# A change to a kernel

A Trainium2 kernel in Tile. Each change is traced through the code before it is run; then its result is given, and at the end why.

## The inputs

From the reference program:

~~~python
D_MODEL = 1024
BATCH = 1
SEQ = 2048
DEPTH = 1
D_MIX = D_MODEL
HEAD_DIM = 64
D_CONV = D_MIX // 4
CONV_GROUPS = D_CONV // HEAD_DIM
D_SGU = D_MIX // 4
SGU_HEADS = D_SGU // HEAD_DIM
D_SB = D_MIX - D_CONV - D_SGU
SB_HEADS = D_SB // HEAD_DIM
D_IN = 2 * D_CONV + 2 * D_SGU + 3 * D_SB
CONV_K = 31
CHUNK = 128
Q_BLOCK = 128
FFN_CONV_K = 3
D_FF = ((8 * D_MODEL // 3 + 127) // 128) * 128
EPS = 1e-6
kernel_name = "hybrid_conv_sgu_stickbreak_block"
_first_inputs = setup_inputs
_narrow_inputs = setup_inputs
~~~

The reference program's inputs, by name, type and shape:

~~~text
x: float32 [1, 2048, 1024]
g_mix: float32 [1, 1024]
w_in: float32 [1, 1024, 2560]
conv_w: float32 [1, 31, 256]
conv_b: float32 [1, 256]
conv_ln_g: float32 [1, 256]
conv_ln_b: float32 [1, 256]
sgu_ln_g: float32 [1, 256]
sgu_ln_b: float32 [1, 256]
sgu_w: float32 [1, 4, 128, 128]
sgu_b: float32 [1, 4, 128]
g_out: float32 [1, 1024]
w_out: float32 [1, 1024, 1024]
g_ffn: float32 [1, 1024]
w_up: float32 [1, 1024, 5632]
ffn_conv_w: float32 [1, 3, 5632]
ffn_conv_b: float32 [1, 5632]
w_down: float32 [1, 2816, 1024]
g_final: float32 [1024]
~~~

## The kernel

This version passes the check below. Parts that the changes do not touch are left out, as marked.

~~~python
from contextlib import ExitStack
import concourse.bass as bass
import concourse.tile as tile
from concourse import mybir
from concourse.masks import make_identity
from concourse._compat import with_exitstack
F32 = mybir.dt.float32
F32R = mybir.dt.float32r
AF = mybir.ActivationFunctionType
ALU = mybir.AluOpType
PSUM = bass.MemoryType.PSUM
DRAM = bass.MemoryType.DRAM
P = 128
EPS = 1e-6
NEG = -1.0e30
# ... lines 16 to 39 left out
):
    nc = tc.nc
    V, G, A, T = nc.vector, nc.gpsimd, nc.scalar, nc.tensor
    S, D = x.shape[1], x.shape[2]
    KD = D // P
    HALF = S // 2
    NTH = HALF // P
    CONV_K = conv_w.shape[1]
    HALO = CONV_K - 1
    D_FF = w_down.shape[1]
    NF = D_FF // P
    NPAIR = 4
    NKB = S // P
    NQ = S // 512
    KH = KD // 2
    xt = x[0].rearrange("(n p) d -> n p d", p=P)
    ot = out[0].rearrange("(n p) d -> n p d", p=P)
    w_in_r = w_in[0].rearrange("(k p) c -> p k c", p=P)
    w_up_r = w_up[0].rearrange("(k p) c -> p k c", p=P)
    w_out_r = w_out[0].rearrange("(k p) c -> k p c", p=P)
    w_down_r = w_down[0].rearrange("(k p) c -> k p c", p=P)
    cpool = ctx.enter_context(tc.tile_pool(name="cpool", bufs=1))
    dpool = ctx.enter_context(tc.tile_pool(name="dpool", bufs=1, space=DRAM))
    qh_d = dpool.tile([NPAIR, P, S], F32R, tag="qh_d", name="qh_d")
    ql_d = dpool.tile([NPAIR, P, S], F32R, tag="ql_d", name="ql_d")
# ... lines 65 to 128 stand in the diff
    convb_c = vec1[:, 24:26]
    convw_c = vec1[:, 26:88]
    sgub_c = vec1[:, 88:92]
    def rstd(dst, ms, tmp):
        V.tensor_scalar(tmp, ms, EPS, None, op0=ALU.add)
        G.tensor_tensor(dst, tmp, mhalf[:, : ms.shape[-1]], op=ALU.pow)
    def mm3(ps, lh, ll, rh, rl, start, stop):
        T.matmul(ps, lh, rh, start=start, stop=False)
        T.matmul(ps, lh, rl, start=False, stop=False)
        T.matmul(ps, ll, rh, start=False, stop=stop)
    def split_pool(hi, lo, src):
        A.copy(hi, src)
        G.tensor_tensor(lo, src, hi, op=ALU.subtract)
    cl, cr = ExitStack(), ExitStack()
    def pool(stack, name, bufs, side="left", space=None):
        kw = {"space": space} if space is not None else {}
        return stack.enter_context(tc.tile_pool(name=name, bufs=bufs, side=side, **kw))
    gp = pool(cl, "gp", 1)
    ep = pool(cl, "ep", 2)
    bp = pool(cl, "bp", 4)
    sp = pool(cl, "sp", 4)
# ... lines 150 to 164 stand in the diff
        wsr = bp.tile([P, 4, P], F32, tag="b4", name="wsr")
        nc.sync.dma_start(wsr, sgu_w[0].rearrange("h t s -> t h s"))
        wsm = bp.tile([P, 4, P], F32, tag="b4", name="wsm")
        for h in range(4):
            G.affine_select(
# ... lines 170 to 176 stand in the diff
        V.tensor_tensor(
            wst_l.rearrange("p h t -> p (h t)"), pt,
            wst_h.rearrange("p h t -> p (h t)"), op=ALU.subtract,
        )
    def load_x(hf, ch):
        hs = []
        for j in range(4):
            xi = xp.tile([P, D], F32, tag="xi", name="xi")
            nc.sync.dma_start(xi, xt[hf * NTH + ch * 4 + j])
            hs.append(xi)
        return hs
    def norm_x(hs):
        for xi in hs:
            junk = bp.tile([P, D], F32, tag="b4", name="junk")
            ms = sp.tile([P, 1], F32, tag="ms", name="ms")
            A.activation(junk, xi, AF.Square, scale=1.0 / 32.0, accum_out=ms)
            tm = sp.tile([P, 1], F32, tag="tm", name="tm")
# ... lines 194 to 196 left out
    def transpose_x(hs):
        hi = hp.tile([P, KD, 512], F32R, tag="hTh", name="hTh")
        lo = hp.tile([P, KD, 512], F32R, tag="hTl", name="hTl")
        for k in range(KD):
            pt = tp.tile([P, 512], F32, tag="tp", name="ptn")
# ... lines 202 to 222 left out
    def proj_t(w, ct, h):
        ps = pj.tile([P, 512], F32, tag="pj", name="pjt")
        cs = slice(ct * P, (ct + 1) * P)
# ... lines 226 to 231 left out
    def proj_d(w, h, jj):
        ps = pj.tile([P, 512], F32, tag="pj", name="pjd")
        ts_ = slice(jj * P, (jj + 1) * P)
# ... lines 235 to 241 left out
    def layernorm(dst, src, gb, bb):
        mv = sp.tile([P, 4, 2], F32, tag="mv", name="mv")
        for j in range(4):
            st = sp.tile([P, 6], F32, tag="st", name="st")
            V.bn_stats(st, src[:, j, :])
            V.bn_aggr(mv[:, j, :], st)
        tm = sp.tile([P, 4], F32, tag="tm4", name="tm4")
# ... lines 249 to 258 left out
        G.tensor_tensor(
            dst, dst, bb.unsqueeze(1).to_broadcast([P, 4, 256]), op=ALU.add
        )
    def branch_rms(y):
        ms = sp.tile([P, 4], F32, tag="ms4", name="ms4")
        for j in range(4):
            jk = bp.tile([P, 256], F32, tag="jk", name="jk", bufs=1)
            A.activation(
                jk, y[:, j, :], AF.Square, scale=1.0 / 16.0, accum_out=ms[:, j : j + 1]
            )
        tm = sp.tile([P, 4], F32, tag="tm4", name="tm4b")
        rs = sp.tile([P, 4], F32, tag="rs4", name="rs4b")
        rstd(rs, ms, tm)
        for j in range(4):
# ... lines 273 to 279 stand in the diff
                )
            row = row0 + t
            yh = ep.tile([P, 512], F32R, tag="eh", name="yh")
            yl = ep.tile([P, 512], F32R, tag="el", name="yl")
            A.mul(yh, pt, gout_c[:, row : row + 1])
            V.scalar_tensor_tensor(
                yl, pt, gout_c[:, row : row + 1], yh, op0=ALU.mult, op1=ALU.subtract
            )
            dma32(yh_d[row, :, tok0 : tok0 + 512], yh)
            dma32(yl_d[row, :, tok0 : tok0 + 512], yl)
    def conv_steps(cvs):
        for t in range(2):
            cv = gp.tile([P, HALF], F32, tag="cv", name="cv", bufs=2)
            cvs.append(cv)
            V.tensor_scalar(
                cv, glu[:, t, 0:HALF], convw_c[:, t : t + 1], convb_c[:, t : t + 1],
                op0=ALU.mult, op1=ALU.add,
            )
            yield
            for kk in range(1, CONV_K):
                V.scalar_tensor_tensor(
                    cv, glu[:, t, kk : kk + HALF],
                    convw_c[:, 2 * kk + t : 2 * kk + t + 1], cv,
                    op0=ALU.mult, op1=ALU.add,
                )
                yield
    def advance(gen, n):
        for _ in range(n):
            next(gen, None)
# ... lines 309 to 315 stand in the diff
                    T.transpose(
                        pt[:, jj, t * P : (t + 1) * P], cvs[t][:, j * P : (j + 1) * P],
                        ident,
                    )
            A.copy(xc[:, 2 * j2 : 2 * j2 + 2, :], pt)
        ya = bp.tile([P, 4, 256], F32, tag="b4", name="ya")
        layernorm(ya, xc, clng, clnb)
# ... lines 323 to 329 stand in the diff
        vh = bp.tile([P, 4, 4, 64], F32R, tag="b4", name="vh")
        vl = bp.tile([P, 4, 4, 64], F32R, tag="b4", name="vl")
        vnv = vn.rearrange("p n (h d) -> p h n d", h=4)
        split_pool(vh, vl, vnv)
        return vh, vl
    def branch_b_tail(uv, vh, vl, hf, q4):
        pm = mp.tile([P, 4, 4, 64], F32, tag="mp", name="pm")
        for h in range(4):
            mm3(pm[:, h], wst_h[:, h, :], wst_l[:, h, :], vh[:, h], vl[:, h], True, True)
        yb = bp.tile([P, 4, 256], F32, tag="b4", name="yb")
        for h in range(4):
            hs_ = slice(h * 64, (h + 1) * 64)
            V.scalar_tensor_tensor(
                yb[:, :, hs_], pm[:, h], sgub_c[:, h : h + 1], uv[:, :, hs_],
# ... lines 344 to 358 stand in the diff
                pg = proj_t(w, 2 + t, hT[ch])
                sg = ep.tile([P, 512], F32, tag="sg", name="sg", bufs=1)
                A.activation(sg, pg, AF.Sigmoid)
                pv = proj_t(w, t, hT[ch])
                V.tensor_tensor(
# ... lines 364 to 371 stand in the diff
        uvs = []
        for q4 in range(2):
            uv = bp.tile([P, 4, 512], F32, tag="uv", name="uv", bufs=2)
            for j in range(4):
# ... lines 376 to 381 stand in the diff
            for ct in range(NPAIR):
                for ch in range(2):
                    ps = proj_t(w, ct, hT[ch])
                    eh = ep.tile([P, 512], F32R, tag="eh", name="eh")
                    el = ep.tile([P, 512], F32R, tag="el", name="el")
                    A.copy(eh, ps)
                    V.tensor_tensor(el, ps, eh, op=ALU.subtract)
# ... lines 389 to 400 stand in the diff
            if hf == 0 and j == 2:
                xs = load_x(1, 0)
                norm_x(xs)
            if hf == 0 and j == 4:
                nxt.append(transpose_x(xs))
                xs = load_x(1, 1)
                norm_x(xs)
            ps = proj_d(w, hT[j // 4], j % 4)
            vt = ep.tile([P, NPAIR, 4, 64], F32R, tag="vt", name="vt", bufs=2)
            psv = ps.rearrange("p (a b d) -> p a b d", a=NPAIR, b=2)
            A.copy(vt[:, :, 0:4:3, :], psv)
            for b in range(2):
                V.tensor_tensor(
                    vt[:, :, 1 + b, :], psv[:, :, b, :], vt[:, :, 3 * b, :],
# ... lines 415 to 426 stand in the diff
    ap_ = pool(cr, "ap", 1, "right")
    tp2 = pool(cr, "tp2", 3, "right")
    zp = pool(cr, "zp", 2, "right", space=PSUM)
    atp = pool(cr, "atp", 2, "right", space=PSUM)
# ... lines 431 to 437 stand in the diff
    otp = pool(cl, "otp", 2, space=PSUM)
    gffn_b = wo.tile([P, D], F32, tag="gffn_b", name="gffn_b")
    wo_h, wo_l = [], []
    def load_wo(f):
        raw = xo.tile([P, D], F32, tag="xo", name="rawo")
        nc.sync.dma_start(raw, w_out_r[f])
        wh = wo.tile([P, D], F32R, tag=f"woh{f}", name=f"woh{f}")
        wl = wo.tile([P, D], F32R, tag=f"wol{f}", name=f"wol{f}")
        split_pool(wh, wl, raw)
        wo_h.append(wh)
        wo_l.append(wl)
    def store_blocks(n, he, ho):
        dst = hc_d[n // NTH, :, (n % NTH) // 2]
        b11, b21 = he[:, 0:512], he[:, 512:1024]
        b12, b22 = ho[:, 0:512], ho[:, 512:1024]
        nc.sync.dma_start(dst[0], b11)
        nc.sync.dma_start(dst[1], b21)
        nc.sync.dma_start(dst[2], b22)
        t3 = xo.tile([P, 512], F32, tag="t3", name="t3", bufs=1)
        G.tensor_tensor(t3, b22, b12, op=ALU.subtract)
        G.tensor_tensor(b12, b12, b11, op=ALU.subtract)
        G.tensor_tensor(b22, b22, b12, op=ALU.subtract)
        G.tensor_tensor(b21, b21, b22, op=ALU.subtract)
        nc.sync.dma_start(dst[3], b22)
# ... lines 462 to 519 stand in the diff
        qB = kv.tile([P, 512], F32R, tag="qB", name="qB")
        dma32(qA[0:64], qh_d[pr, 0:64, t_s])
        dma32(qA[64:128], ql_d[pr, 0:64, t_s])
        dma32(qB[0:64], ql_d[pr, 64:128, t_s])
        dma32(qB[64:128], qh_d[pr, 64:128, t_s])
        return qA, qB
    def load_kv(kc, pr):
        k_s = slice(kc * 512, (kc + 1) * 512)
        kA = kv.tile([P, 512], F32R, tag="kA", name="kA")
        kB = kv.tile([P, 512], F32R, tag="kB", name="kB")
        kL = kv.tile([P, 512], F32R, tag="kL", name="kL")
        vv = kv.tile([P, 4, 256], F32R, tag="vv", name="vv")
        dma32(kA[0:64], kh_d[pr, 0:64, k_s])
# ... lines 533 to 543 left out
    class Pair:
        def __init__(self, qs, pr):
            self.qs, self.pr = qs, pr
            self.q = load_q(qs, pr)
            self.carry = {}
            self.kv = {}
            self.po = None
    def front(p, kc, hd, j):
        if kc not in p.kv:
            p.kv[kc] = load_kv(kc, p.pr)
        kt, kL = p.kv[kc][hd], p.kv[kc][2]
        qt = p.q[hd]
        diag = kc == p.qs
        hr = slice(64 * hd, 64 * hd + 64)
# ... lines 558 to 564 stand in the diff
        om = ap_.tile([P, 513], F32, tag="om", name="om", bufs=10)
        be = ap_.tile([P, 512], F32, tag="be", name="be", bufs=10)
        A.activation(om[:, :w_], pz[:, :w_], AF.Sigmoid, scale=-0.125)
        A.activation(be[:, :w_], pz[:, :w_], AF.Sigmoid, scale=0.125)
        if diag:
            V.memset(om[:, w_ : w_ + 1], 1.0)
            init = 1.0
        else:
            init = p.carry[hd, j]
            V.tensor_copy(om[:, w_ : w_ + 1], init)
        V.tensor_tensor_scan(
            om[:, 0:w_][:, ::-1], om[:, 0:w_][:, ::-1], be[:, 0:w_][:, ::-1],
            initial=init, op0=ALU.mult, op1=ALU.bypass,
# ... lines 578 to 581 left out
    def transpose_a(p, kc, hd, b, a4):
        j0 = b if kc == p.qs else 0
        c_ = slice(j0 * P, 512)
        pt = atp.tile([P, 512], F32, tag="atp", name="pat")
# ... lines 586 to 594 left out
    def times_v(p, kc, hd, b, ah, al, c_):
# ... lines 596 to 599 left out
        first = kc == p.qs and b == 0
        T.matmul(po[:, c_], vb, ah[:, c_], start=first, stop=False)
        T.matmul(po[:, c_], vb, al[:, c_], start=False, stop=kc == 0 and b == 3)
    def finish_pair(p, sq):
        pr = p.pr
        yp = tp2.tile([P, 512], F32, tag="tmp", name="yp", bufs=2)
        tmp = tp2.tile([P, 512], F32, tag="tmp", name="tmp", bufs=2)
        for hd in range(2):
            hr = slice(64 * hd, 64 * hd + 64)
            other = slice(64 * (1 - hd), 64 * (1 - hd) + 64)
            A.copy(tmp[hr], p.po[hd][other])
            V.tensor_tensor(yp[hr], p.po[hd][hr], tmp[hr], op=ALU.add)
        ych = yc.tile([P, 512], F32R, tag="ych", name="ych")
        ycl = yc.tile([P, 512], F32R, tag="ycl", name="ycl")
# ... lines 614 to 625 stand in the diff
            T.matmul(
                pq[:, j : j + 1], sq[:, j * P : (j + 1) * P], ones, start=True, stop=True
            )
        rc = yb_.tile([P, 4], F32, tag="rc", name="rc")
        rct = yb_.tile([P, 4], F32, tag="rct", name="rct")
        V.tensor_scalar(rct, pq[:, :4], 1.0 / 512.0, EPS, op0=ALU.mult, op1=ALU.add)
        G.tensor_tensor(rc, rct, mhalf[:, :4], op=ALU.pow)
        return rc
    units = [
        (qs, pr, kc, hd)
        for qs in range(NQ)
        for pr in range(NPAIR)
        for kc in range(qs, -1, -1)
# ... lines 639 to 650 stand in the diff
            qs, pr, kc, hd = units[u]
            if (qs, pr) not in pairs:
                pairs[qs, pr] = Pair(qs, pr)
            a4s.setdefault(u, []).append(front(pairs[qs, pr], kc, hd, j))
            if s_ == 0:
# ... lines 656 to 661 stand in the diff
            parts_t[u, b] = transpose_a(pairs[qs, pr], kc, hd, b, a4s[u])
        if 0 <= s_ - LAG_V < 4 * NU:
            u, b = divmod(s_ - LAG_V, 4)
            qs, pr, kc, hd = units[u]
            p = pairs[qs, pr]
            times_v(p, kc, hd, b, *parts_t.pop((u, b)))
# ... lines 668 to 685 stand in the diff
    wu = pool(cr, "wu", 8, "right")
    r3 = pool(cr, "r3", 2, "right")
    sm = pool(cr, "sm", 6, "right")
    s3 = pool(cr, "s3", 2, "right")
    halo = s3.tile([P, 2 * NF, 2], F32, tag="halo", name="halo", bufs=1)
    def small(dt=F32, nm="sm"):
        return sm.tile([P, 512], dt, tag="sm", name=nm)
    def raw_tile(i):
        return r3.tile([P, D], F32, tag=f"raw{i}", name=f"raw{i}")
    def v4(t):
        return t.rearrange("p (k c) -> p k c", k=4)
    def w_parts(src, nm):
        hi = wu.tile([P, KH, P], F32R, tag="wuh", name=f"wh{nm}")
        lo = wu.tile([P, KH, P], F32R, tag="wul", name=f"wl{nm}")
        split_pool(hi, lo, src)
        return hi, lo
    def up_weights(f):
        raw = []
        for s_ in range(2):
            r_ = raw_tile(s_).rearrange("p (k c) -> p k c", k=KD)
            c0 = s_ * D_FF + f * P
            nc.sync.dma_start(r_, w_up_r[:, :, c0 : c0 + P])
            raw.append(r_)
        a11, a12 = raw[0][:, 0:KH, :], raw[0][:, KH:KD, :]
        a21, a22 = raw[1][:, 0:KH, :], raw[1][:, KH:KD, :]
        s1, s2 = v4(small(nm="s1")), v4(small(nm="s2"))
        V.tensor_tensor(s1, a21, a22, op=ALU.add)
        V.tensor_tensor(s2, s1, a11, op=ALU.subtract)
        yield w_parts(a11, "11")
        yield w_parts(a12, "12")
        V.tensor_tensor(a12, a12, s2, op=ALU.subtract)
        yield w_parts(a12, "4")
        yield w_parts(s2, "2")
        V.tensor_tensor(a11, a11, a21, op=ALU.subtract)
# ... lines 720 to 725 stand in the diff
    cl.close()
    cl = ExitStack()
    th = pool(cl, "th", 56)
    wk = pool(cl, "wk", 8)
    ups = pool(cl, "ups", 8, space=PSUM)
    def bank(nm):
# ... lines 732 to 744 stand in the diff
                for j in range(4):
                    T.transpose(
                        pt[:, j * P : (j + 1) * P], st[j][:, k * P : (k + 1) * P], ident
                    )
                hi, lo = t_tile("thh"), t_tile("thl")
                A.copy(hi, pt)
                V.tensor_tensor(lo, pt, hi, op=ALU.subtract)
                parts.append((hi, lo))
            yield parts
    def add(dst, ps, other):
        V.tensor_tensor(dst, ps, other, op=ALU.add)
        return dst
    def token_view(t, c):
        return t.rearrange("p (j c t) -> p j c t", c=2, t=P)[:, :, c, :]
    def up_quad(hf, f, parts, blocks, hook):
        us = []
        for s_ in range(2):
            u = wk.tile([P, 2 + HALF], F32, tag="wk", name=f"u{s_}")
# ... lines 763 to 770 left out
        def prod(i):
            ps = bank("prod")
# ... lines 773 to 791 left out
        for s_ in range(2):
# ... lines 793 to 795 left out
            t_ = wk.tile([P, 2 + HALF], F32, tag="wk", name=f"t{s_}")[:, :HALF]
# ... lines 797 to 800 left out
            for j in (1, 0):
                V.scalar_tensor_tensor(
                    t_, u[:, j : j + HALF], cw(j), t_, op0=ALU.mult, op1=ALU.add
                )
            gv.append(t_)
        A.activation(gv[0], gv[0], AF.Silu)
        V.tensor_tensor(gv[1], gv[0], gv[1], op=ALU.mult)
        return gv[1]
    PRODUCTS = [
        (0, "11", ((0, 0), (0, 1), (1, 0), (1, 1))),
        (1, "21", ((0, 0),)),
        (6, "22", ((0, 1),)),
        (5, "3", ((1, 0), (1, 1))),
        (3, "1", ((0, 1), (1, 1))),
# ... lines 815 to 856 stand in the diff
            if t_ is not None:
                dst.append(t_)
    def act_parts(hf, sb, m):
# ... lines 860 to 866 stand in the diff
                    "f p t -> p f t"
                ),
            )
            hi = wu.tile([P, KH, P], F32R, tag="wuh", name="sah")[:, :n, :]
            lo = wu.tile([P, KH, P], F32R, tag="wul", name="sal")[:, :n, :]
            A.copy(hi, ar)
# ... lines 873 to 879 stand in the diff
            if i >= len(hblk):
                take(hgen, hblk, i + 1 - len(hblk))
            return hblk[i]
        d_gen, d_w = down_weights(PRODUCTS[0][1]), []
        order = [r_ * NFH + f for f in range(NFH) for r_ in range(2)]
        e = None
        for qi, f in enumerate(order):
            nxt = []
            if qi + 1 < NF:
                gen = up_weights(order[qi + 1])
                hook = lambda: take(gen, nxt, 1)
# ... lines 891 to 899 left out
            f0 = f - NFH
# ... lines 901 to 903 left out
            d_ = wk.tile([P, 2 + HALF], F32, tag="wk", name="d_")
# ... lines 905 to 917 left out
            a_ = wk.tile([P, 2 + HALF], F32, tag="wk", name="acc")[:, :D]
# ... lines 919 to 923 left out
        for si, (pi, m) in enumerate(steps):
            if m == 0:
# ... lines 926 to 928 left out
                else:
# ... lines 930 to 932 left out
                    if hf == 0:
                        hgen = h_blocks(1)
                        up_gen = up_weights(0)
            sb, _, outs = PRODUCTS[pi]
# ... lines 937 to 941 left out
            ps = bank("pd")
# ... lines 943 to 955 left out
            for r_ in range(2):
                n = 2 * m + r_
                ms = s3.tile([P, 2], F32, tag="ms", name="msf")
                for c_ in range(2):
                    A.activation(
                        small(nm="jkf"), acc[n][:, c_ * 512 : (c_ + 1) * 512], AF.Square,
                        scale=1.0 / 32.0, accum_out=ms[:, c_ : c_ + 1],
                    )
                tm = s3.tile([P, 1], F32, tag="tm", name="tmf")
# ... lines 965 to 981 left out
def kernel(**inputs):
# ... lines 983 to 988 left out
    arrays, args = {}, []
    for name in _INS:
        a = _np.ascontiguousarray(inputs[name])
        arrays[f"in_{name}_dram"] = a
        args.append(
            nc.dram_tensor(
                f"in_{name}_dram", a.shape, _mybir.dt.from_np(a.dtype), kind="ExternalInput"
            ).ap()
        )
# ... lines 998 to 1004 stand in the diff
    return got[0]
~~~

## The check

Each version is built for the chip and then run in the instruction-level simulator with its race detector on. The run must end, and the outputs must be finite and agree with the reference within bounds. A version can fail by a data race, a semaphore race, a deadlock, NaN or inf, wrong values, a read of memory that it has not written, or a refusal by the build. The simulator fills memory that was never written with NaN and refuses most reads of bytes that still belong to an earlier tile. Tile gives a tile its slot at its first write; tiles of one tag take their slots in the order in which the code first writes them, while other ready work may be reordered; a deadlock over slots is found when the kernel is built.

## Change 1, to the kernel above

~~~diff
--- before.py
+++ after.py
@@ -65,64 +65,22 @@
     kh_d = dpool.tile([NPAIR, P, S], F32R, tag="kh_d", name="kh_d")
     kl_d = dpool.tile([NPAIR, P, S], F32R, tag="kl_d", name="kl_d")
     v_d = dpool.tile([NKB, P, NPAIR * 256], F32R, tag="v_d", name="v_d")
-    yh_d = dpool.tile([4, P, S], F32R, tag="yh_d", name="yh_d")
-    yl_d = dpool.tile([4, P, S], F32R, tag="yl_d", name="yl_d")
+    yh_d = dpool.tile([8, P, S], F32R, tag="yh_d", name="yh_d")
+    yl_d = dpool.tile([8, P, S], F32R, tag="yl_d", name="yl_d")
     x1_d = dpool.tile([NKB, P, D], F32, tag="x1_d", name="x1_d")
     NFH = NF // 2
     s_d = dpool.tile([2, 7, NFH, P, 512], F32, tag="s_d", name="s_d")
+    wd_d = dpool.tile([4, P, NFH, 512], F32, tag="wd_d", name="wd_d")
     hc_d = dpool.tile([2, 7, 4, P, 512], F32, tag="hc_d", name="hc_d")
     def dma32(dst, src):
         nc.sync.dma_start(dst.bitcast(F32), src.bitcast(F32))
     ident = cpool.tile([P, P], F32, tag="ident", name="ident")
-    make_identity(nc, ident)
     ident_r = cpool.tile([P, P], F32R, tag="ident_r", name="ident_r")
-    V.tensor_copy(ident_r, ident)
     mask_r = cpool.tile([P, P], F32R, tag="mask_r", name="mask_r")
     mhalf = cpool.tile([P, 16], F32, tag="mhalf", name="mhalf")
-    V.memset(mhalf, -0.5)
     ones = cpool.tile([P, 1], F32, tag="ones", name="ones")
-    V.memset(ones, 1.0)
     vec1 = cpool.tile([P, 92], F32, tag="vec1", name="vec1")
     vec2 = cpool.tile([P, 176], F32, tag="vec2", name="vec2")
-    rffn = cpool.tile([P, NKB], F32, tag="rffn", name="rffn")
-    with tc.tile_pool(name="ini", bufs=1) as ini, tc.tile_pool(
-        name="inips", bufs=2, space=PSUM
-    ) as inips:
-        mf = ini.tile([P, P], F32, tag="mf", name="mf")
-        V.memset(mf, NEG)
-        m2 = ini.tile([P, P], F32, tag="m2", name="m2")
-        G.affine_select(
-            out=m2, in_=mf, pattern=[[1, P]], compare_op=ALU.is_ge,
-            fill=0.0, base=0, channel_multiplier=-1,
-        )
-        V.tensor_copy(mask_r, m2)
-        r1 = ini.tile([92, P], F32, tag="r1", name="r1")
-        for row, src in (
-            (0, g_mix), (8, g_ffn), (16, g_out), (24, conv_b),
-        ):
-            n = src.shape[1] // P
-            nc.sync.dma_start(r1[row : row + n], src[0].rearrange("(k p) -> k p", p=P))
-        nc.sync.dma_start(r1[26:88], conv_w[0].rearrange("k (t p) -> (k t) p", p=P))
-        nc.sync.dma_start(r1[88:92], sgu_b[0])
-        pt = inips.tile([P, 512], F32, tag="ip", name="pt1")
-        T.transpose(pt[:, :92], r1, ident[:92, :92])
-        V.tensor_copy(vec1, pt[:, :92])
-        for h in range(2):
-            r2 = ini.tile([88, P], F32, tag="r2", name=f"r2_{h}")
-            if h == 0:
-                nc.sync.dma_start(
-                    r2, ffn_conv_w[0, 0:2].rearrange("j (c p) -> (j c) p", p=P)
-                )
-            else:
-                nc.sync.dma_start(
-                    r2[:44], ffn_conv_w[0, 2].rearrange("(c p) -> c p", p=P)
-                )
-                nc.sync.dma_start(
-                    r2[44:88], ffn_conv_b[0].rearrange("(c p) -> c p", p=P)
-                )
-            pt = inips.tile([P, 512], F32, tag="ip", name=f"pt2_{h}")
-            T.transpose(pt[:, :88], r2, ident[:88, :88])
-            V.tensor_copy(vec2[:, 88 * h : 88 * h + 88], pt[:, :88])
     gmix_c = vec1[:, 0:8]
     gffn_c = vec1[:, 8:16]
     gout_c = vec1[:, 16:24]
@@ -150,15 +108,55 @@
     xp = pool(cl, "xp", 4)
     tp = pool(cl, "tp", 2, space=PSUM)
     mp = pool(cl, "mp", 1, space=PSUM)
+    bt = pool(cl, "bt", 1, space=PSUM)
     hp = pool(cr, "hp", 2, "right")
     wp = pool(cr, "wp", 5, "right")
     rp = pool(cr, "rp", 2, "right")
-    pj = pool(cr, "pj", 4, "right", space=PSUM)
+    pj = pool(cr, "pj", 3, "right", space=PSUM)
     wst_h = gp.tile([P, 4, P], F32R, tag="wst_h", name="wst_h")
     wst_l = gp.tile([P, 4, P], F32R, tag="wst_l", name="wst_l")
     glu = gp.tile([P, 2, HALO + HALF], F32, tag="glu", name="glu")
     lnc = [gp.tile([P, 256], F32, tag=f"ln{n}", name=f"ln{n}") for n in range(4)]
     clng, clnb, slng, slnb = lnc
+    def constants():
+        make_identity(nc, ident)
+        V.tensor_copy(ident_r, ident)
+        V.memset(mhalf, -0.5)
+        V.memset(ones, 1.0)
+        mf = bp.tile([P, P], F32, tag="b4", name="mf")
+        V.memset(mf, NEG)
+        m2 = bp.tile([P, P], F32, tag="b4", name="m2")
+        G.affine_select(
+            out=m2, in_=mf, pattern=[[1, P]], compare_op=ALU.is_ge,
+            fill=0.0, base=0, channel_multiplier=-1,
+        )
+        V.tensor_copy(mask_r, m2)
+        r1 = bp.tile([92, P], F32, tag="b4", name="r1")
+        for row, src in ((0, g_mix), (8, g_ffn), (16, g_out), (24, conv_b)):
+            n = src.shape[1] // P
+            nc.sync.dma_start(r1[row : row + n], src[0].rearrange("(k p) -> k p", p=P))
+        nc.sync.dma_start(r1[26:88], conv_w[0].rearrange("k (t p) -> (k t) p", p=P))
+        nc.sync.dma_start(r1[88:92], sgu_b[0])
+        pt = bt.tile([P, 512], F32, tag="bt", name="pt1")
+        T.transpose(pt[:, :92], r1, ident[:92, :92])
+        V.tensor_copy(vec1, pt[:, :92])
+    def ffn_constants():
+        for h in range(2):
+            r_ = bp.tile([88, P], F32, tag="b4", name="r_")
+            if h == 0:
+                nc.sync.dma_start(
+                    r_, ffn_conv_w[0, 0:2].rearrange("j (c p) -> (j c) p", p=P)
+                )
+            else:
+                nc.sync.dma_start(
+                    r_[:44], ffn_conv_w[0, 2].rearrange("(c p) -> c p", p=P)
+                )
+                nc.sync.dma_start(
+                    r_[44:88], ffn_conv_b[0].rearrange("(c p) -> c p", p=P)
+                )
+            pt = bt.tile([P, 512], F32, tag="bt", name="pt2")
+            T.transpose(pt[:, :88], r_, ident[:88, :88])
+            V.tensor_copy(vec2[:, 88 * h : 88 * h + 88], pt[:, :88])
     def branch_constants():
         for t_, src in zip(lnc, (conv_ln_g, conv_ln_b, sgu_ln_g, sgu_ln_b)):
             nc.sync.dma_start(t_, src[0].partition_broadcast(P))
@@ -170,7 +168,7 @@
                 out=wsm[:, h, :], in_=wsr[:, h, :], pattern=[[-1, P]],
                 compare_op=ALU.is_ge, fill=0.0, base=0, channel_multiplier=1,
             )
-        pt = tp.tile([P, 512], F32, tag="tp", name="ptw")
+        pt = bt.tile([P, 512], F32, tag="bt", name="ptw")
         for h in range(4):
             T.transpose(pt[:, h * P : (h + 1) * P], wsm[:, h, :], ident)
         A.copy(wst_h.rearrange("p h t -> p (h t)"), pt)
@@ -273,7 +271,7 @@
             V.tensor_scalar(y[:, j, :], y[:, j, :], rs[:, j : j + 1], None, op0=ALU.mult)
     def store_t(src, row0, tok0):
         for t in range(2):
-            pt = tp.tile([P, 512], F32, tag="tp", name="pst")
+            pt = bt.tile([P, 512], F32, tag="bt", name="pst")
             for j in range(4):
                 T.transpose(
                     pt[:, j * P : (j + 1) * P], src[:, j, t * P : (t + 1) * P], ident
@@ -309,7 +307,7 @@
     def branch_a_tail(cvs, hf, q4):
         xc = bp.tile([P, 4, 256], F32, tag="b4", name="xc")
         for j2 in range(2):
-            pt = tp.tile([P, 2, 256], F32, tag="tp", name="pta")
+            pt = bt.tile([P, 2, 256], F32, tag="bt", name="pta")
             for jj in range(2):
                 j = q4 * 4 + j2 * 2 + jj
                 for t in range(2):
@@ -323,7 +321,7 @@
         A.activation(xc, ya, AF.Sigmoid)
         G.tensor_tensor(ya, ya, xc, op=ALU.mult)
         branch_rms(ya)
-        store_t(ya, 0, hf * HALF + q4 * 512)
+        return lambda: store_t(ya, 0, hf * HALF + q4 * 512)
     def branch_b_norm(uv):
         vn = uv[:, :, 256:512]
         layernorm(vn, vn, slng, slnb)
@@ -344,15 +342,43 @@
                 op0=ALU.add, op1=ALU.mult,
             )
         branch_rms(yb)
-        store_t(yb, 2, hf * HALF + q4 * 512)
+        return lambda: store_t(yb, 2, hf * HALF + q4 * 512)
+    def down_blocks():
+        for f in range(NFH):
+            r0 = xp.tile([P, D], F32, tag="xi", name="wd0")
+            r1 = xp.tile([P, D], F32, tag="xi", name="wd1")
+            nc.sync.dma_start(r0, w_down_r[f])
+            nc.sync.dma_start(r1, w_down_r[NFH + f])
+            b11, b12, b21, b22 = r0[:, 0:512], r0[:, 512:D], r1[:, 0:512], r1[:, 512:D]
+            t3 = xp.tile([P, D], F32, tag="xi", name="wd3")[:, 0:512]
+            G.tensor_tensor(t3, b22, b12, op=ALU.subtract)
+            G.tensor_tensor(b12, b12, b11, op=ALU.subtract)
+            G.tensor_tensor(b22, b22, b12, op=ALU.subtract)
+            G.tensor_tensor(b21, b21, b22, op=ALU.subtract)
+            for i, t_ in enumerate((b12, b22, t3, b21)):
+                nc.sync.dma_start(wd_d[i, :, f, :], t_)
+            yield
+    xs = load_x(0, 0)
+    constants()
     V.memset(glu[:, :, 0:HALO], 0.0)
-    xs = load_x(0, 0)
     norm_x(xs)
     hT = [transpose_x(xs)]
     w = load_w(0)
     xs = load_x(0, 1)
     norm_x(xs)
     hT.append(transpose_x(xs))
+    wd_gen = down_blocks()
+    later = []
+    def after(n, fn):
+        later.append([n, fn])
+    def tick():
+        for e in list(later):
+            e[0] -= 1
+            if e[0] <= 0:
+                later.remove(e)
+                e[1]()
+    def put_off_store(fn, n):
+        after(n, fn)
     for hf in range(2):
         for ch in range(2):
             for t in range(2):
@@ -364,8 +390,10 @@
                     glu[:, t, HALO + ch * 512 : HALO + (ch + 1) * 512], pv, sg,
                     op=ALU.mult,
                 )
+                tick()
         if hf == 0:
             branch_constants()
+            ffn_constants()
         cvs = []
         conv = conv_steps(cvs)
         w = load_w(512)
@@ -376,6 +404,7 @@
                 ps = proj_d(w, hT[q4], j)
                 A.activation(uv[:, j, :], ps, AF.Gelu)
                 advance(conv, 2)
+                tick()
             uvs.append((uv, *branch_b_norm(uv)))
         for c0, hd, ld in ((1536, kh_d, kl_d), (1024, qh_d, ql_d)):
             w = load_w(c0)
@@ -389,12 +418,12 @@
                     t0 = hf * HALF + ch * 512
                     dma32(hd[ct, :, t0 : t0 + 512], eh)
                     dma32(ld[ct, :, t0 : t0 + 512], el)
-                    advance(conv, 3)
+                    advance(conv, 2 if c0 == 1536 else 3)
+                    if hf == 0 and ch == 1:
+                        advance(wd_gen, 2 if ct < 2 else 1)
+                    tick()
                     if c0 == 1536 and ct in (0, 2) and ch == 1:
-                        branch_b_tail(*uvs[ct // 2], hf, ct // 2)
-        advance(conv, 62)
-        if hf == 0:
-            V.tensor_copy(glu[:, :, 0:HALO], glu[:, :, HALF : HALF + HALO])
+                        after(3, branch_b_tail(*uvs[ct // 2], hf, ct // 2))
         w = load_w(2048)
         nxt = []
         for j in range(NTH):
@@ -415,12 +444,20 @@
                     op=ALU.subtract,
                 )
             dma32(v_d[hf * NTH + j], vt.rearrange("p a b d -> p (a b d)"))
-            if j in (2, 5):
-                branch_a_tail(cvs, hf, j // 4)
+            advance(conv, 2)
+            tick()
+            if j == 3:
+                advance(conv, 62)
+                if hf == 0:
+                    V.tensor_copy(glu[:, :, 0:HALO], glu[:, :, HALF : HALF + HALO])
+            if j in (3, 6):
+                after(3, branch_a_tail(cvs, hf, j // 4))
         if hf == 0:
             w = load_w(0)
             nxt.append(transpose_x(xs))
             hT = nxt
+    while later:
+        tick()
     cr.close()
     cr = ExitStack()
     kv = pool(cr, "kv", 2, "right")
@@ -431,7 +468,7 @@
     cl.close()
     cl = ExitStack()
     wo = pool(cl, "wo", 1)
-    yc = pool(cl, "yc", 6)
+    yc = pool(cl, "yc", 2)
     yb_ = pool(cl, "yb_", 2)
     xo = pool(cl, "xo", 2)
     opp = pool(cl, "opp", 2, space=PSUM)
@@ -462,58 +499,58 @@
         nc.sync.dma_start(dst[4], t3)
         nc.sync.dma_start(dst[5], b12)
         nc.sync.dma_start(dst[6], b21)
-    def out_proj(qs, ycs, rc):
+    def out_loads(n):
+        ts_ = slice(n * P, (n + 1) * P)
+        x1 = xo.tile([P, D], F32, tag="xo", name="x1")
+        nc.sync.dma_start(x1, xt[n])
+        t = []
+        for src, tag in ((yh_d, "yh"), (yl_d, "yl")):
+            y = yb_.tile([P, 8, P], F32R, tag=tag, name=tag)
+            for f in (0, 4):
+                dma32(y[:, f : f + 4], src[f : f + 4, :, ts_].rearrange("f p t -> p f t"))
+            t.append(y)
+        return x1, *t
+    def out_proj(qs, rc):
         even = None
+        nxt = out_loads(qs * 4)
         for j in range(4):
             n = qs * 4 + j
-            x1 = xo.tile([P, D], F32, tag="xo", name="x1")
-            nc.sync.dma_start(x1, xt[n])
-            yh = yb_.tile([P, 4, P], F32R, tag="yabh", name="yabh")
-            yl = yb_.tile([P, 4, P], F32R, tag="yabl", name="yabl")
-            ts_ = slice(n * P, (n + 1) * P)
-            dma32(yh, yh_d[:, :, ts_].rearrange("f p t -> p f t"))
-            dma32(yl, yl_d[:, :, ts_].rearrange("f p t -> p f t"))
-            js = slice(j * P, (j + 1) * P)
+            x1, yh, yl = nxt
             for nh in range(2):
                 cs = slice(nh * 512, (nh + 1) * 512)
-                ps = opp.tile([P, 512], F32, tag="opp", name="pab")
-                for f in range(4):
-                    mm3(
-                        ps, yh[:, f, :], yl[:, f, :], wo_h[f][:, cs], wo_l[f][:, cs],
-                        f == 0, f == 3,
-                    )
-                    if f < 3:
-                        yield
-                V.tensor_tensor(x1[:, cs], ps, x1[:, cs], op=ALU.add)
-                yield
-                ps = opp.tile([P, 512], F32, tag="opp", name="pc")
-                for f in range(4):
-                    mm3(
-                        ps, ycs[f][0][:, js], ycs[f][1][:, js],
-                        wo_h[4 + f][:, cs], wo_l[4 + f][:, cs], f == 0, f == 3,
-                    )
-                    if f < 3:
-                        yield
-                V.scalar_tensor_tensor(
-                    x1[:, cs], ps, rc[:, j : j + 1], x1[:, cs],
-                    op0=ALU.mult, op1=ALU.add,
-                )
-                if nh == 1:
-                    nc.sync.dma_start(x1_d[n], x1)
-                    h = xo.tile([P, D], F32, tag="h", name="h")
-                    ms = yb_.tile([P, 1], F32, tag="ms", name="ms2")
-                    A.activation(h, x1, AF.Square, scale=1.0 / 32.0, accum_out=ms)
-                    tm = yb_.tile([P, 1], F32, tag="tm", name="tm2")
-                    r = yb_.tile([P, 1], F32, tag="r", name="r_ffn")
-                    rstd(r, ms, tm)
-                    V.scalar_tensor_tensor(
-                        h, x1, r, gffn_b, op0=ALU.mult, op1=ALU.mult
-                    )
-                    if j % 2 == 0:
-                        even = h
+                if nh == 1 and j < 3:
+                    nxt = out_loads(n + 1)
+                for g in range(2):
+                    ps = opp.tile([P, 512], F32, tag="opp", name="pab")
+                    for f in range(4 * g, 4 * g + 4):
+                        mm3(
+                            ps, yh[:, f, :], yl[:, f, :], wo_h[f][:, cs], wo_l[f][:, cs],
+                            f % 4 == 0, f % 4 == 3,
+                        )
+                        if f % 4 < 3:
+                            yield
+                    if g == 0:
+                        V.tensor_tensor(x1[:, cs], ps, x1[:, cs], op=ALU.add)
                     else:
-                        store_blocks(n, even, h)
-                yield
+                        V.scalar_tensor_tensor(
+                            x1[:, cs], ps, rc[:, j : j + 1], x1[:, cs],
+                            op0=ALU.mult, op1=ALU.add,
+                        )
+                    if nh == 1 and g == 1:
+                        nc.sync.dma_start(x1_d[n], x1)
+                        h = xo.tile([P, D], F32, tag="h", name="h")
+                        ms = yb_.tile([P, 1], F32, tag="ms", name="ms2")
+                        A.activation(h, x1, AF.Square, scale=1.0 / 32.0, accum_out=ms)
+                        tm = yb_.tile([P, 1], F32, tag="tm", name="tm2")
+                        r = yb_.tile([P, 1], F32, tag="r", name="r_ffn")
+                        rstd(r, ms, tm)
+                        G.tensor_scalar(h, x1, r, 1.0, op0=ALU.mult, op1=ALU.mult)
+                        G.tensor_tensor(h, h, gffn_b, op=ALU.mult)
+                        if j % 2 == 0:
+                            even = h
+                        else:
+                            store_blocks(n, even, h)
+                    yield
     def load_q(qs, pr):
         t_s = slice(qs * 512, (qs + 1) * 512)
         qA = kv.tile([P, 512], F32R, tag="qA", name="qA")
@@ -558,7 +595,9 @@
         w_ = P * (j + 1) if diag else 512
         j_s = slice(j * P, (j + 1) * P)
         pz = zp.tile([P, 512], F32, tag="zp", name="pz")
-        T.matmul(pz[:, :w_], qt[:, j_s], kt[:, :w_], start=True, stop=False)
+        anchor[0] = T.matmul(
+            pz[:, :w_], qt[:, j_s], kt[:, :w_], start=True, stop=False
+        )
         T.matmul(pz[:, :w_], qt[hr, j_s], kL[hr, :w_], start=False, stop=not diag)
         if diag:
             T.matmul(pz[:, w_ - P : w_], ident_r, mask_r, start=False, stop=True)
@@ -614,12 +653,14 @@
         gc = gout_c[:, 4 + pr : 5 + pr]
         A.mul(ych, yp, gc)
         V.scalar_tensor_tensor(ycl, yp, gc, ych, op0=ALU.mult, op1=ALU.subtract)
+        t_s = slice(p.qs * 512, (p.qs + 1) * 512)
+        dma32(yh_d[4 + pr, :, t_s], ych)
+        dma32(yl_d[4 + pr, :, t_s], ycl)
         if pr == 0:
             A.square(sq, yp)
         else:
             A.square(tmp, yp)
             V.tensor_tensor(sq, sq, tmp, op=ALU.add)
-        return ych, ycl
     def rms_c(sq):
         pq = opp.tile([P, 512], F32, tag="opp", name="pq")
         for j in range(4):
@@ -639,12 +680,14 @@
         for hd in range(2)
     ]
     pairs = {}
-    ycs, sqs = {}, {}
+    anchor = [None]
+    sqs = {}
     filler = iter(())
     debt = 0.0
     LAG_T, LAG_V = 7, 9
     NU = len(units)
     a4s, parts_t = {}, {}
+    start_fill = None
     for s_ in range(4 * NU + LAG_V):
         if s_ < 4 * NU:
             u, j = divmod(s_, 4)
@@ -656,6 +699,16 @@
                 nc.sync.dma_start(gffn_b, g_ffn[0].partition_broadcast(P))
             if s_ < 24 and s_ % 3 == 0:
                 load_wo(s_ // 3)
+        if s_ == start_fill:
+            q_done = max(sqs)
+            filler = out_proj(q_done, rms_c(sqs[q_done]))
+        qs = units[min(s_ // 4, NU - 1)][0]
+        if s_ < 4 * NU:
+            debt += 1.08 * 64.0 / (32 * (qs + 1))
+        while debt >= 1.0:
+            with tc.issue_after(anchor[0].ins):
+                next(filler, None)
+            debt -= 1.0
         if 0 <= s_ - LAG_T < 4 * NU:
             u, b = divmod(s_ - LAG_T, 4)
             qs, pr, kc, hd = units[u]
@@ -668,18 +721,12 @@
             if kc == 0 and hd == 1 and b == 3:
                 if pr == 0:
                     sqs[qs] = yb_.tile([P, 512], F32, tag="sq", name="sq", bufs=1)
-                    ycs[qs] = []
-                ycs[qs].append(finish_pair(p, sqs[qs]))
+                finish_pair(p, sqs[qs])
                 if pr == NPAIR - 1:
                     for _ in filler:
                         pass
-                    filler = out_proj(qs, ycs[qs], rms_c(sqs[qs]))
-        qs = units[min(s_ // 4, NU - 1)][0]
-        if s_ < 4 * NU:
-            debt += 1.4 * 64.0 / (32 * (qs + 1))
-        while debt >= 1.0:
-            next(filler, None)
-            debt -= 1.0
+                    filler = iter(())
+                    start_fill = s_ + 3 if s_ < 4 * NU else s_
     last = filler
     cr.close()
     cr = ExitStack()
@@ -720,6 +767,20 @@
         yield w_parts(a11, "3")
         yield w_parts(s1, "1")
         yield w_parts(a22, "22")
+    def stage_h(hf, b, narrow):
+        if narrow:
+            st = [small(nm="hst") for _ in range(4)]
+            for j in range(4):
+                nc.sync.dma_start(st[j], hc_d[hf, b, j])
+            return st
+        st = []
+        for j in (0, 2):
+            t_ = wk.tile([P, 2 + HALF], F32, tag="wk", name="hst2")[:, :HALF]
+            t_ = t_.rearrange("p (j c) -> p j c", j=2)
+            nc.sync.dma_start(t_, hc_d[hf, b, j : j + 2].rearrange("j p c -> p j c"))
+            st += [t_[:, 0, :], t_[:, 1, :]]
+        return st
+    first_block = stage_h(0, 0, True)
     up_parts = list(up_weights(0))
     for _ in last:
         pass
@@ -732,13 +793,12 @@
         return ups.tile([P, 512], F32, tag="ups", name=nm)
     def t_tile(nm):
         return th.tile([P, 512], F32R, tag="t", name=nm)
-    def h_blocks(hf):
+    def h_blocks(hf, first=None):
+        staged = [first] if first else []
         for b in range(7):
-            st = []
-            for j in range(4):
-                t_ = small(nm="hst")
-                nc.sync.dma_start(t_, hc_d[hf, b, j])
-                st.append(t_)
+            while len(staged) < min(7, b + (3 if hf == 0 else 1)):
+                staged.append(stage_h(hf, len(staged), hf == 1))
+            st = staged[b]
             parts = []
             for k in range(KH):
                 pt = bank("pth")
@@ -815,42 +875,23 @@
         (4, "2", ((0, 1), (1, 0), (1, 1))),
         (2, "4", ((1, 0),)),
     ]
+    DIRECT = {"11": (0, 0), "21": (NFH, 0), "22": (NFH, 512)}
+    COMBINED = {"1": 0, "2": 1, "3": 2, "4": 3}
     def down_weights(tb):
-        for f in range(NFH):
-            lo_, hi_ = slice(0, 512), slice(512, 1024)
-            need = {
-                "11": (lo_, None), "21": (None, lo_), "22": (None, hi_),
-                "3": (hi_, hi_), "1": (slice(0, 1024), None),
-                "2": (slice(0, 1024), hi_), "4": (slice(0, 1024), slice(0, 1024)),
-            }[tb]
-            t = []
-            for r_ in range(2):
-                if need[r_] is None:
-                    t.append(None)
-                    continue
-                t_ = raw_tile(r_)
-                nc.sync.dma_start(t_[:, need[r_]], w_down_r[r_ * NFH + f, :, need[r_]])
-                t.append(t_)
-            def sub(dst, a, b):
-                V.tensor_tensor(dst, a, b, op=ALU.subtract)
-                return dst
-            if tb == "11":
-                src = t[0][:, lo_]
-            elif tb == "21":
-                src = t[1][:, lo_]
-            elif tb == "22":
-                src = t[1][:, hi_]
-            elif tb == "3":
-                src = sub(t[1][:, hi_], t[1][:, hi_], t[0][:, hi_])
+        for f0 in range(0, NFH, 2):
+            n = min(2, NFH - f0)
+            t_ = raw_tile(f0 // 2 % 2).rearrange("p (f c) -> p f c", f=2)[:, :n, :]
+            if tb in DIRECT:
+                r_, c0 = DIRECT[tb]
+                src = w_down_r[r_ + f0 : r_ + f0 + n, :, c0 : c0 + 512]
+                src = src.rearrange("f p c -> p f c")
             else:
-                src = sub(t[0][:, hi_], t[0][:, hi_], t[0][:, lo_])
-                if tb != "1":
-                    src = sub(t[1][:, hi_], t[1][:, hi_], src)
-                if tb == "4":
-                    src = sub(t[1][:, lo_], t[1][:, lo_], src)
-            hi, lo = t_tile("dwh"), t_tile("dwl")
-            split_pool(hi, lo, src)
-            yield hi, lo
+                src = wd_d[COMBINED[tb], :, f0 : f0 + n, :]
+            nc.sync.dma_start(t_, src)
+            for i in range(n):
+                hi, lo = t_tile("dwh"), t_tile("dwl")
+                split_pool(hi, lo, t_[:, i, :])
+                yield hi, lo
     def take(gen, dst, n):
         for _ in range(n):
             t_ = next(gen, None)
@@ -860,7 +901,7 @@
         parts = []
         for f0 in (0, 4, 8):
             n = min(4, NFH - f0)
-            ar = v4(small(nm="ar"))[:, :n, :]
+            ar = v4(th.tile([P, 512], F32, tag="t", name="ar"))[:, :n, :]
             nc.sync.dma_start(
                 ar,
                 s_d[hf, sb, f0 : f0 + n, :, m * P : (m + 1) * P].rearrange(
@@ -873,7 +914,7 @@
             V.tensor_tensor(lo, ar, hi, op=ALU.subtract)
             parts += [(hi[:, i, :], lo[:, i, :]) for i in range(n)]
         return parts
-    hgen = h_blocks(0)
+    hgen = h_blocks(0, first_block)
     hblk = []
     for hf in range(2):
         def blocks(i):
@@ -998,7 +1039,7 @@
     for i, (shape, dtype) in enumerate(_OUTS):
         dt = _mybir.dt.from_np(_np.dtype(dtype))
         args.append(nc.dram_tensor(f"out_{i}_dram", shape, dt, kind="ExternalOutput").ap())
-    with _tile.TileContext(nc) as tc:
+    with _tile.TileContext(nc, schedule_with_timeline_sim=True) as tc:
         kernel_body(tc, *args)
     r = _run(nc, [arrays], core_ids=[0])
     got = tuple(r.results[0][f"out_{i}_dram"] for i in range(len(_OUTS)))
~~~

### Trace

1. The hunks in order.
 - Constants: `yh_d`/`yl_d` grow from 4 to 8 rows, `wd_d` is new and `rffn` goes. The `ini` block becomes `constants()`/`ffn_constants()` on `bp` tag `b4` and PSUM pool `bt`.
 - Pools: `bt` 1, `pj` 4 to 3. `ptw`, `pst` and `pta` move to `bt`.
 - Tails: the branch tails return lambdas, fired by `after`/`tick`.
 - `down_blocks` writes `wd_d` through `xp` tag `xi`.
 - Phase loop: `tick()` calls added, conv advances changed, the tails moved to j = 3, 6.
 - `yc` 6 to 2.
 - `out_loads`/`out_proj` read all 8 rows from DRAM.
 - `anchor`, `start_fill` and `issue_after` appear; the filler block moves ahead of the transposes.
 - `finish_pair` stores its rows to DRAM.
 - `stage_h`, `first_block`, a new `down_weights`, `ar` on `th`, and a scheduling flag.

2. PSUM in the first phase. `pm` is `[P, 4, 4, 64]` F32, 4096 bytes, two banks. The old total is tp 2 + mp 2 + pj 4 = 8; the new one is 2 + 2 + 1 + 3 = 8. The Trainium skill gives 8 banks of 2 KiB per partition, so it fits exactly.

3. Constants. Are they written before use? `constants()` precedes `norm_x`, whose `rstd` reads `mhalf`. `r1` rows 0-7, 8-15, 16-23, 24-25, 26-87 and 88-91 make all 92. `vec2` is filled at hf 0, halves 0:88 and 88:176, well before its FFN use. `rffn` has no reader in printed lines; lines 966-981 are left out. Closed as far as the print goes.

4. Does a deferred store overfill the four `b4` slots? `vh`, `vl` for two q4 fill all four. `branch_b_tail(0)` reads vh0/vl0 in `mm3`, then writes `yb`, so a slot frees first. Its store fires at the third tick, at ct 2, ch 0, before tail 1 at ct 2, ch 1. Tail 1's store fires at c0 = 1024, ct 0, ch 0. For branch a at hf 0, the tail at j = 3 fires at the j = 6 tick, ahead of the second tail, whose store fires at hf 1's second glu tick. At j = 4 `norm_x` needs junk slots with one `ya` held, so three remain. After hf 1, `while later: tick()` drains the rest. The lambdas capture function parameters, so no late binding of `hf` or `q4` matters.

5. Conv. There are 2 × 31 = 62 yields; `advance(conv, 62)` at j = 3 finishes both `cv` tiles before the tail reads them, and the halo copy follows. Closed by that line.

6. Down blocks. NF = 22, NFH = 11. Advances per c0 are 2 + 2 + 1 + 1 = 6, over two c0 values 12, at least 11, so all of `wd_d` is written. Stored order `(b12, b22, t3, b21)` gives 0: b12-b11, 1: b22-(b12-b11), 2: b22-b12, 3: b21-that of 1. `COMBINED` maps "1", "2", "3", "4" to the same indices and the old `sub` chains give the same values. For f0 = 10, n = 1, and the slice `[:, :1, :]` matches. `xi` has 4 slots and each trip takes 3; earlier `xs` tiles were already transposed.

7. `out_proj` body. Rows 0-3 come from `store_t`, rows 4-7 from `finish_pair`. g = 0 adds, g = 1 scales by `rc`. The flags `f % 4 == 0` and `f % 4 == 3` bracket each group in its own `opp` tile. The GpSimd operands `h, x1, r, gffn_b` are in SBUF, so the rule that GpSimd cannot touch PSUM is kept. `anchor[0]` is set by `front` at s_ = 0 before any `issue_after`. Correct in itself.

8. When is `out_proj` created? The only place is `if s_ == start_fill:` followed by `filler = out_proj(q_done, rms_c(sqs[q_done]))`. `start_fill` is set lower in the same loop body, after `times_v` and `finish_pair`. Count NU: 4 pairs × 2 heads × (1+2+3+4) = 80 units, so 4·NU = 320. The loop is `range(4 * NU + LAG_V)` = range(329), s_ from 0 to 328.
 - qs = 0: 8 units, the last one is u = 7, b = 3, met at s_ = 31 + 9 = 40; `start_fill` = 43, met three trips later. `max(sqs)` is 0 then, because pr 0 of qs 1 finishes later.
 - qs = 1: 24 units done, 95 + 9 = 104, `start_fill` 107, met.
 - qs = 2: 48 units done, 191 + 9 = 200, `start_fill` 203, met.
 - qs = 3: u = 79, b = 3, s_ = 319 + 9 = 328, the last trip.

9. The last trip: is `start_fill` ever tested again? At s_ = 328 the test `s_ == start_fill` runs near the top with the value 203 and is false. Further down, `for _ in filler: pass` drains what remains of qs 2, then `filler = iter(())`, then `start_fill = s_ + 3 if s_ < 4 * NU else s_` sets 328. The loop ends; the next printed line is `last = filler`. That is the empty iterator, and `for _ in last: pass` does nothing. In the old code the assignment `filler = out_proj(qs, ycs[qs], rms_c(sqs[qs]))` stood right there, so `last` was qs 3's generator. The new version never runs `out_proj` for qs = 3.

10. What goes unwritten? `out_proj(3)` covers n = 12..15: `x1_d[12..15]` and, through `store_blocks` at n = 13 and 15, `hc_d[1, :, 2]` and `hc_d[1, :, 3]` ((13 % 8)//2 = 2, (15 % 8)//2 = 3). No other printed line writes these. Their readers remain: `stage_h(1, b, True)` does `nc.sync.dma_start(st[j], hc_d[hf, b, j])` for j = 0..3, so j = 2 and 3 load never-written DRAM, and the transposes and `A.copy(hi, pt)` consume it. The final residual for tokens 1536-2047 needs `x1_d[12..15]` as well; its lines are left out.

11. Remaining places. `stage_h` at hf 0 keeps two blocks ahead: 4 `wk` tiles when paused, 6 while staging, plus two `u` tiles makes 8 of 8. It fits, though parts of `up_quad` are left out. `first_block` holds 4 `sm` slots and `s1`/`s2` take the other 2 of 6. `yc` with 2 bufs per tag suffices now that the tiles end at their DMA. `ar` on `th` has the same 2 KiB shape.

12. Weighing. No build or slot fault was established before the simulation. Certain on every schedule is that the last quarter of `hc_d` is read without a write. The values there are NaN in the simulator, so NaN is the alternative label. Since the fault is a read of memory the kernel never wrote, that reading is forecast as the first failure.

Verdict before the run: it reads memory that it has not written, or goes out of bounds (chance of passing: 4 in 100).

### Result

The version was refused by the build.

~~~text
ValueError: Not enough space for pool "atp" with 4 kb per partition, max_allocated=0 in MemoryType.PSUM. There was 1 banks left
  Pool allocated at kernel.py:103
  line 1043, in kernel: kernel_body(tc, *args)
~~~

## Trying a fix

The message refuses PSUM pool `atp`: it wants 4 KiB per partition, which is 2 banks, and 1 is left. Step 2 counted only the first phase. After `cr.close()` removes `pj`, the old `cl` still holds `tp` 2, `mp` 2 and `bt` 1; `zp` adds 2, making 7 of 8. The new `bt` set this off, since without it exactly 2 remained. `cl.close()` comes only after `atp`. The repair must release the left banks before `zp` and `atp` open; all their uses are already traced, so moving the close keeps `bt` and both double buffers. The later count is zp 2 + atp 2 + opp 2 + otp 2 = 8. The same patch mends steps 9 and 10: `last` must be the generator for qs 3.

~~~diff
--- before.py
+++ after.py
@@ -464,8 +464,8 @@
     ap_ = pool(cr, "ap", 1, "right")
     tp2 = pool(cr, "tp2", 3, "right")
+    cl.close()
+    cl = ExitStack()
     zp = pool(cr, "zp", 2, "right", space=PSUM)
     atp = pool(cr, "atp", 2, "right", space=PSUM)
-    cl.close()
-    cl = ExitStack()
     wo = pool(cl, "wo", 1)
     yc = pool(cl, "yc", 2)
@@ -728,5 +728,5 @@
                     filler = iter(())
                     start_fill = s_ + 3 if s_ < 4 * NU else s_
-    last = filler
+    last = out_proj(NQ - 1, rms_c(sqs[NQ - 1]))
     cr.close()
     cr = ExitStack()
~~~

At `atp`, only `zp` holds PSUM, so 6 banks are free, and the phase ends at exactly 8. `last` now writes `x1_d[12..15]` and the missing `hc_d` blocks before the left pools close; `rms_c` runs after the old filler is drained. The risk is a hidden second fault: `wk` reaches 8 of 8 beside left-out lines of `up_quad`, and `ar` now shares the 56 `th` slots. SBUF totals look close but within bounds. A pass is likelier than not. Chance of passing: 72 in 100.

The patched version passed the check.

The run confirms the two edits, the moved close and the new `last`, together; neither fault's edit was tested alone, and the patched version was not run on a chip. For the check, the patch cures both the bank overflow and the lost `out_proj` of qs 3. It keeps `bt` and the double buffers. One bank of `zp` or `atp` can now be one that `bt` used, so its first write may have to wait for the last use of the tile there. The repair was said to need the close before both `zp` and `atp`; the count asks less, since with 7 banks held after `zp`, a close of `cl` between the two would also have left room for `atp`. The `else s_` of `start_fill` stays without effect.

## Why change 1 failed

The sum that decides the build is taken at each pool opening over every pool still open on either stack, against the 8 banks of 2 KiB per partition on the Trainium skill's PSUM page. Before the change, `cl` held 4 banks there and `zp` and `atp` filled the other 4 exactly, so the late `cl.close()` did no harm.

The second fault has its own rule: a value set in a loop's last trip, below the test that reads it, is never seen by that test. The old assignment of `filler` built the generator in that trip, so `last` received it.

On a chip. The build refuses this version, so no program exists and nothing reaches a chip.

The trace in hindsight. Step 2 stopped too soon. Its sum "2 + 2 + 1 + 3 = 8" is right for the first phase, but it closed there, without counting the moment when the next phase's pools open. Step 12's "No build or slot fault was established" rests on that omission, and its forecast named a later failure than the one that came first.

Steps 8 to 10 hold on recount. The build stopped before this fault could matter, so its result was never seen alone. The patched version lacks it: it sets `last = out_proj(NQ - 1, rms_c(sqs[NQ - 1]))`.

To carry over. When a change adds or enlarges a PSUM pool on one of two pool stacks that close at different times, or moves a close, add up the banks at every pool opening, including the moment when the next phase's pools open before the old stack closes.
